# A change to a kernel

A Trainium2 kernel in Tile. Each change is traced through the code before it is run; then its result is given, and at the end why.

## The inputs

From the reference program:

~~~python
D_MODEL = 1024
BATCH = 1
SEQ = 256
DEPTH = 2
N_EVEN = (DEPTH + 1) // 2
N_ODD = DEPTH // 2
D_FF = 2816
FFN_RES = 0.5
NORM_EPS = 1e-6
POOL_WINDOWS = (2, 4, 8, 16)
N_POOL_GROUPS = 4
POOL_WIDTH = D_MODEL // 2
POOL_GROUP = POOL_WIDTH // N_POOL_GROUPS
CONV_WIDTH = D_MODEL // 2
CONV_KERNEL = 31
AB_IN = POOL_WIDTH + 2 * CONV_WIDTH
AB_OUT = POOL_WIDTH + CONV_WIDTH
N_HEADS = 16
HEAD_DIM = 64
ATTN_WIDTH = N_HEADS * HEAD_DIM
N_IDX_HEADS = 8
IDX_DIM = 64
TOPK_MAX = 256
Q_BLOCK = 128
C_SPLITS = (ATTN_WIDTH, ATTN_WIDTH, ATTN_WIDTH, N_IDX_HEADS * IDX_DIM, IDX_DIM, N_IDX_HEADS)
C_IN = sum(C_SPLITS)
REL_BUCKETS = 32
REL_MAX_DIST = 128
kernel_name = 'hybrid_pool_conv_dsa_macaron'
_first_inputs = setup_inputs
~~~

The reference program's inputs, by name, type and shape:

~~~text
x: float32 [1, 256, 1024]
ffn1_norm: float32 [2, 1024]
ffn1_w_gate: float32 [2, 1024, 2816]
ffn1_w_up: float32 [2, 1024, 2816]
ffn1_w_down: float32 [2, 2816, 1024]
mix_norm: float32 [2, 1024]
ffn2_norm: float32 [2, 1024]
ffn2_w_gate: float32 [2, 1024, 2816]
ffn2_w_up: float32 [2, 1024, 2816]
ffn2_w_down: float32 [2, 2816, 1024]
ab_w_in: float32 [1, 1024, 1536]
pool_w: float32 [1, 4, 128, 128]
pool_scale: float32 [1, 512]
conv_w: float32 [1, 31, 512]
conv_b: float32 [1, 512]
conv_ln_g: float32 [1, 512]
conv_ln_b: float32 [1, 512]
ab_w_out: float32 [1, 1024, 1024]
c_w_in: float32 [1, 1024, 3656]
c_w_out: float32 [1, 1024, 1024]
rel_bias: float32 [32, 16]
final_norm: float32 [1024]
~~~

## The kernel

This version passes the check below.

~~~python
from contextlib import ExitStack
import concourse.bass as bass
import concourse.tile as tile
from concourse import mybir
from concourse.masks import make_identity
from concourse._compat import with_exitstack
F32 = mybir.dt.float32
F32R = mybir.dt.float32r
AF = mybir.ActivationFunctionType
ALU = mybir.AluOpType
PSUM = bass.MemoryType.PSUM
DRAM = bass.MemoryType.DRAM
P = 128
SEQ = 256
DM = 1024
NCH = DM // P
NFF = 22
EPS = 1e-6
NEG = -3.0e38
SENT = -3.3e38
BIG = 1.0e30
TOPK = 64
IDX_SCALE = 512.0 ** -0.5
POOL_WINDOWS = (2, 4, 8, 16)
TAPS = 31
LAG = 2
WARM = (11, 3)
AHEAD = 3
ROUNDS = 8
ON_ACT = 6
ZW = 256 + 4 * (ROUNDS - 1)
@with_exitstack
def tile_trunk(ctx: ExitStack, tc: tile.TileContext, d: dict, out: bass.AP):
    nc = tc.nc
    pe = nc.tensor
    act = nc.scalar
    dve = nc.vector
    pool = nc.gpsimd
    cpool = ctx.enter_context(tc.tile_pool(name="consts", bufs=1))
    wpool = ctx.enter_context(tc.tile_pool(name="weights", bufs=1))
    spool = ctx.enter_context(tc.tile_pool(name="state", bufs=1))
    tpool = ctx.enter_context(tc.tile_pool(name="temps", bufs=1))
    pspool = ctx.enter_context(tc.tile_pool(name="psum", bufs=1, space=PSUM))
    dpool = ctx.enter_context(tc.tile_pool(name="scratch", bufs=1, space=DRAM))
    ctx.enter_context(tc.manual_schedule())
    uid = [0]
    def nm(s):
        uid[0] += 1
        return f"{s}_{uid[0]}"
    def bank(tag):
        return pspool.tile([P, 512], F32, tag=tag, name=nm(tag), bufs=1)
    def t1():
        return tpool.tile([P, 256], F32, tag="t1", name=nm("t1"), bufs=8)
    def t15():
        return tpool.tile([P, 384], F32, tag="t15", name=nm("t15"), bufs=6)
    def keep():
        return tpool.tile([P, 384], F32, tag="keep", name=nm("keep"), bufs=4)
    def small(w):
        return tpool.tile([P, w], F32, tag=f"sm{w}", name=nm("sm"), bufs=8)
    def f32(ap):
        return ap.bitcast(F32)
    stream = []
    def add_gu(arr, n, width=256):
        for i in range(n):
            stream.append(("gu", arr, i, width))
    def add_d(arr, i):
        stream.append(("d", arr, i, DM))
    def add_ffn(n):
        gu, dn = d[f"gu{n}"], d[f"dn{n}"]
        for i in range(NFF):
            stream.append(("gu", gu, i, 256))
            if i >= 3:
                add_d(dn, i - 3)
        for i in range(NFF - 3, NFF):
            add_d(dn, i)
    add_ffn(0)
    for i in (0, 1, 2, 3, 5, 4):
        stream.append(("gu", d["ab_in"], i, 256))
    for i in (2, 3, 0, 1, 4, 5, 6, 7):
        add_d(d["ab_out"], i)
    add_ffn(1)
    add_ffn(2)
    add_gu(d["c_qi"], 2)
    add_gu(d["c_kw"], 1, 72)
    for i in range(8):
        add_d(d["c_v"], i)
    add_gu(d["c_qk"], 8)
    for i in range(8):
        add_d(d["c_out"], i)
    add_ffn(3)
    raw_bufs = {"gu": 3, "d": 3}
    hi_bufs = {"gu": 3, "d": 5}
    lo_bufs = {"gu": 3, "d": 5}
    order = {k: [n for n, e in enumerate(stream) if e[0] == k] for k in ("gu", "d")}
    raws, parts = {}, {}
    issued = {"gu": 0, "d": 0}
    begun = {"gu": 0, "d": 0}
    split = {"gu": 0, "d": 0}
    spent = {"gu": 0, "d": 0}
    state = {"used": 0}
    def upcoming(count):
        left = [k for k in ("gu", "d") if count[k] < len(order[k])]
        return sorted(left, key=lambda k: order[k][count[k]])
    def issue():
        while True:
            kinds = [k for k in upcoming(issued) if issued[k] - split[k] < raw_bufs[k]]
            if not kinds:
                return
            kind = kinds[0]
            n = order[kind][issued[kind]]
            _, arr, i, width = stream[n]
            shape = [P, NCH, width] if kind == "gu" else [P, DM]
            raw = wpool.tile(shape, F32, tag=f"raw_{kind}", name=nm("raw"), bufs=raw_bufs[kind])
            if n == 0:
                nc.sync.dma_start(raw[:, 0:4], arr[i, :, 0:4])
                nc.sync.dma_start(raw[:, 4:8], arr[i, :, 4:8])
            else:
                nc.sync.dma_start(raw, arr[i])
            raws[n] = raw
            issued[kind] += 1
    def begin(kind):
        k = order[kind][begun[kind]]
        width = stream[k][3]
        issue()
        begun[kind] += 1
        shape = [P, NCH, width] if kind == "gu" else [P, DM]
        hi = wpool.tile(shape, F32R, tag=f"hi_{kind}", name=nm("hi"), bufs=hi_bufs[kind])
        parts[k] = [hi, None]
        for c in pieces(kind):
            act.copy(hi[:, c], raws[k][:, c])
    def pieces(kind, halves=False):
        if kind == "gu":
            return slice(0, 4), slice(4, 8)
        return (slice(0, 512), slice(512, 1024)) if halves else (slice(None),)
    def pump(n, eng=dve):
        for _ in range(n):
            kinds = [k for k in upcoming(split) if split[k] - spent[k] < lo_bufs[k]]
            if not kinds:
                return False
            kind = kinds[0]
            k = order[kind][split[kind]]
            width = stream[k][3]
            shape = [P, NCH, width] if kind == "gu" else [P, DM]
            if begun[kind] == split[kind]:
                begin(kind)
            hi = parts[k][0]
            lo = wpool.tile(shape, F32R, tag=f"lo_{kind}", name=nm("lo"), bufs=lo_bufs[kind])
            parts[k][1] = lo
            for n, c in enumerate(pieces(kind, eng is None)):
                e = eng or (pool, dve)[n]
                e.tensor_tensor(lo[:, c], raws[k][:, c], f32(hi[:, c]), op=ALU.subtract)
            split[kind] += 1
            issue()
        return True
    def highs(n):
        for _ in range(n):
            assert begun["gu"] - spent["gu"] < hi_bufs["gu"]
            begin("gu")
    def take(kind):
        k = state["used"]
        state["used"] += 1
        assert stream[k][0] == kind, (k, stream[k], kind)
        return k
    def ahead_of(kind):
        k = take(kind)
        while order[kind].index(k) >= begun[kind]:
            highs(1)
        return k
    def weights(kind):
        k = take(kind)
        lows(kind, k)
        return parts[k]
    def lows(kind, k):
        while order[kind].index(k) >= split[kind]:
            assert pump(1), ("no buffer", k, kind)
    def done(kind, n=1):
        spent[kind] += n
    ident = cpool.tile([P, P], F32, name="ident")
    make_identity(nc, ident)
    ones = cpool.tile([P, P], F32, name="ones")
    pool.memset(ones, 1.0 / 512.0)
    mhalf = cpool.tile([P, 2], F32, name="mhalf")
    pool.memset(mhalf, -0.5)
    cpk = cpool.tile([P, 32], F32, name="cpk")
    convb, lng, lnb, pscale = (cpk[:, 4 * i:4 * i + 4] for i in range(4))
    rcount = cpk[:, 16:32]
    escr = dpool.tile([16, 384], F32, name="escr")
    eall = dpool.tile([16, P, 384], F32, name="eall")
    xs = [[spool.tile([P, 512], F32, name=f"x{t}{h}") for h in range(2)] for t in range(2)]
    hT = spool.tile([P, NCH, 2, SEQ], F32R, name="hT")
    def wide_tile():
        return spool.tile([P, 4 * ZW], F32, tag="gain", name=nm("gain"), bufs=1)
    def load_gain(name):
        row = d[name]
        g = wide_tile()
        pool.dma_start(g[:, 0:DM], bass.AP(tensor=row.tensor, offset=row.offset, ap=[[0, P], [1, DM]]))
        return g[:, 0:512], g[:, 512:1024]
    def norm_half(t, half, accs, coef, ss):
        x = xs[t][half]
        if accs is not None:
            dve.scalar_tensor_tensor(x, accs[half], coef, x, op0=ALU.mult, op1=ALU.add)
        junk = tpool.tile([P, 512], F32, tag="bm", name=nm("junk"), bufs=2)
        act.activation(junk, x, AF.Square, scale=1.0 / 32.0, accum_out=ss[:, half:half + 1])
    def norm_apply(t, ss, g):
        ms = small(1)
        dve.scalar_tensor_tensor(ms, ss[:, 0:1], EPS, ss[:, 1:2], op0=ALU.add, op1=ALU.add)
        rstd = small(1)
        pool.tensor_tensor(rstd, ms, mhalf[:, 0:1], op=ALU.pow)
        for half in range(2):
            h = tpool.tile([P, 512], F32, tag="h", name=nm("h"), bufs=4)
            dve.scalar_tensor_tensor(h, xs[t][half], rstd, g[half],
                                     op0=ALU.mult, op1=ALU.mult)
            yield h
    def transpose_half(t, half, hs, tag, lo=True):
        b = bank(tag)
        for q in range(4):
            pe.transpose(b[:, q * P:(q + 1) * P], hs[half][:, q * P:(q + 1) * P], ident)
        ts = slice(t * P, t * P + P)
        bv = b.rearrange("p (c n) -> p c n", c=4)
        hi = hT[:, half * 4:half * 4 + 4, 0, ts]
        act.copy(hi, bv)
        def rest():
            dve.tensor_tensor(hT[:, half * 4:half * 4 + 4, 1, ts], bv, f32(hi), op=ALU.subtract)
        if lo:
            rest()
        return rest
    def preload(func):
        act.activation(small(1), mhalf[:, 0:1], func)
    ATAG = (("a0", "a1"), ("b0", "b1"))
    def narrow_group(dst, w, cols):
        hi, lo = w
        seq = [(hi, c, part) for part in range(2) for c in range(NCH)]
        seq += [(lo, c, 0) for c in range(NCH)]
        for n, (wt, c, part) in enumerate(seq):
            pe.matmul(dst, wt[:, c, cols], hT[:, c, part, :], start=n == 0, stop=n == len(seq) - 1)
    def narrow(tag, w):
        b = bank(tag)
        narrow_group(b[:, 0:256], w, slice(0, P))
        narrow_group(b[:, 256:512], w, slice(P, 2 * P))
        return b
    def paired(tags, w):
        hi, lo = w
        bvs = []
        for q, tag in enumerate(tags):
            cols = slice(q * P, q * P + P)
            b = bank(tag)
            for c in range(NCH):
                pe.matmul(b, hi[:, c, cols], hT[:, c, 0:2, :], start=c == 0, stop=False,
                          skip_group_check=True)
            for c in range(NCH):
                pe.matmul(b[:, 0:256], lo[:, c, cols], hT[:, c, 0, :], start=False,
                          stop=c == NCH - 1, skip_group_check=True)
            bvs.append(b.rearrange("p (l n) -> p l n", l=2))
        return bvs
    def wide(items, finish_b, pumps=True, ahead=2, second=None):
        banks = []
        for n, (k, cols, _) in enumerate(items):
            if n == len(items) - 1:
                finish_b()
            bs = []
            w = parts[k]
            for cs, tag in cols:
                m = cs.stop - cs.start
                b = bank(tag)
                bv = b[:m].rearrange("p (l n) -> p l n", l=2)
                for c in range(NCH):
                    pe.matmul(bv[:, :, 0:P], w[0][:, c, cs], hT[:, c, 0:2, 0:P],
                              start=c == 0, stop=False, skip_group_check=True)
                bs.append((bv, cs))
            banks.append(bs)
        pump(ahead)
        ended = set()
        for n in second or range(len(items)):
            (k, cols, use), bs = items[n], banks[n]
            lows("gu", k)
            w = parts[k]
            for bv, cs in bs:
                for c in range(NCH):
                    pe.matmul(bv[:, :, P:2 * P], w[0][:, c, cs], hT[:, c, 0:2, P:2 * P],
                              start=False, stop=False, skip_group_check=True)
                for c in range(NCH):
                    pe.matmul(bv[:, 0, :], w[1][:, c, cs], hT[:, c, 0, :],
                              start=False, stop=c == NCH - 1, skip_group_check=True)
            before = next(k for k in range(len(items) + 1) if k not in ended)
            ended.add(n)
            done("gu", next(k for k in range(len(items) + 1) if k not in ended) - before)
            use([bv for bv, _ in bs])
            if pumps:
                pump(1)
    def wide_sum(bv, m=P, dst=None):
        t = t1()
        act.copy(t[:m], bv[:, 1, :])
        if dst is None:
            dst = t
        dve.tensor_tensor(dst[:m], bv[:, 0, :], t[:m], op=ALU.add)
        return dst
    def new_split():
        hi = spool.tile([P, SEQ], F32R, tag="kt_hi", name=nm("kh"), bufs=8)
        lo = spool.tile([P, SEQ], F32R, tag="kt_lo", name=nm("kl"), bufs=8)
        return hi, lo
    def down_mm(acc, kt, w, t, half, start, stop):
        ts = slice(t * P, t * P + P)
        hs = slice(half * 512, half * 512 + 512)
        n = 0
        for a, b in ((0, 0), (0, 1), (1, 0)):
            pe.matmul(acc, kt[a][:, ts], w[b][:, hs], start=start and n == 0, stop=stop and n == 2)
            n += 1
    def down_all(accs, kt, w, first):
        for t in range(2):
            for half in range(2):
                down_mm(accs[t][half], kt, w, t, half, first, False)
    def new_accs():
        return [[bank(ATAG[t][h]) for h in range(2)] for t in range(2)]
    def tail(accs, kts, ws, coef, g, units=(1, 1), turn=(0, 1)):
        n = len(kts)
        def mm(t, half, k):
            down_mm(accs[t][half], kts[k], ws[k], t, half, False, k == n - 1)
        ss = small(2)
        for half in range(2):
            for k in range(n):
                mm(0, half, k)
            pump(units[half])
            norm_half(0, half, accs[0], coef, ss)
        ha = list(norm_apply(0, ss, g))
        for k in range(n):
            mm(1, 0, k)
        ssb = small(2)
        for k in range(n):
            mm(1, 1, k)
            if k == turn[0]:
                transpose_half(0, 0, ha, ATAG[0][0])
            elif k == turn[1]:
                rest = transpose_half(0, 1, ha, ATAG[0][1], lo=False)
                norm_half(1, 0, accs[1], coef, ssb)
                rest()
        done("d", n)
        norm_half(1, 1, accs[1], coef, ssb)
        hb = list(norm_apply(1, ssb, g))
        def finish_b():
            for half in range(2):
                transpose_half(1, half, hb, ATAG[1][half])
        return finish_b
    def gate(gv, uv):
        s = t1()
        act.activation(s, gv, AF.Silu)
        m = t1()
        dve.tensor_tensor(m, s, uv, op=ALU.mult)
        hi, lo = new_split()
        act.copy(hi, m)
        dve.tensor_tensor(lo, m, f32(hi), op=ALU.subtract)
        return hi, lo
    def ffn(n, finish_b, gname, final=None, extra=None, first=None):
        kts = [None] * NFF
        T = 4
        def use(i):
            def f(bvs):
                gv = wide_sum(bvs[0])
                uv = wide_sum(bvs[1])
                kts[i] = gate(gv, uv)
            return f
        def hidden(i, tags=None):
            bvs = paired(tags or (("g0", "g1") if i % 2 else ("g2", "g3")), weights("gu"))
            pump(2)
            use(i)(bvs)
            done("gu")
        if finish_b is None:
            kts[0:2] = first
            hidden(2, ("a0", "a1"))
        else:
            tags = [("g0", "g1"), ("g2", "g3"), ("a0", "a1")]
            two = (slice(0, P), slice(P, 2 * P))
            wide([(ahead_of("gu"), list(zip(two, tags[i])), use(i)) for i in range(3)], finish_b)
        g = load_gain(gname)
        accs = None
        for i in range(3, NFF):
            hidden(i)
            if accs is None:
                accs = new_accs()
            if i == 7 and extra is not None:
                extra()
            w = weights("d")
            if i < NFF - 2:
                down_all(accs, kts[i - 3], w, i == 3)
                pump(2)
                done("d")
            elif i == NFF - 2:
                kept = w
            else:
                down_all(accs, kts[i - 4], kept, False)
                pump(2)
                done("d")
                held = [w]
        held += [weights("d") for _ in range(T - 1)]
        kts = kts[NFF - T:]
        if final is None:
            return tail(accs, kts, held, 0.5, g)
        ss = small(2)
        for half in range(2):
            for k in range(T):
                down_mm(accs[0][half], kts[k], held[k], 0, half, False, k == T - 1)
            norm_half(0, half, accs[0], 0.5, ss)
        ha = norm_apply(0, ss, g)
        def store_a(half):
            nc.sync.dma_start(final[0:P, half * 512:half * 512 + 512], next(ha))
        store_a(0)
        ss = small(4)
        dve.memset(ss[:, 3:4], EPS)
        hs = [tpool.tile([P, 512], F32, tag="h", name=nm("h"), bufs=4) for _ in range(2)]
        todo = []
        for n, (half, cols) in enumerate(((0, slice(0, 512)), (1, slice(0, 256)),
                                          (1, slice(256, 512)))):
            if n < 2:
                for k in range(T):
                    down_mm(accs[1][half], kts[k], held[k], 1, half, False, k == T - 1)
            x = xs[1][half][:, cols]
            dve.scalar_tensor_tensor(x, accs[1][half][:, cols], 0.5, x, op0=ALU.mult, op1=ALU.add)
            junk = tpool.tile([P, 512], F32, tag="bm", name=nm("junk"), bufs=2)
            act.activation(junk[:, cols], x, AF.Square, scale=1.0 / 32.0, accum_out=ss[:, n:n + 1])
            todo.append((hs[half][:, cols], x, g[half][:, cols]))
            if n == 0:
                store_a(1)
                dve.tensor_tensor(*todo[0], op=ALU.mult)
        dve.scalar_tensor_tensor(ss[:, 3:4], ss[:, 0:1], ss[:, 3:4], ss[:, 1:2],
                                 op0=ALU.add, op1=ALU.add)
        dve.tensor_tensor(*todo[1], op=ALU.mult)
        ms = small(1)
        dve.tensor_tensor(ms, ss[:, 2:3], ss[:, 3:4], op=ALU.add)
        dve.tensor_tensor(*todo[2], op=ALU.mult)
        rstd = small(1)
        pool.tensor_tensor(rstd, ms, mhalf[:, 0:1], op=ALU.pow)
        act.activation(hs[0], hs[0], AF.Copy, scale=rstd)
        nc.sync.dma_start(final[P:2 * P, 0:512], hs[0])
        dve.tensor_scalar(hs[1], hs[1], rstd, None, op0=ALU.mult)
        act.dma_start(final[P:2 * P, 512:1024], hs[1])
        return None
    packs = {}
    def load_pack(j):
        dg = tpool.tile([P, 4 * ROUNDS, 32], F32, tag="wd", name=nm("wd"), bufs=2)
        pool.dma_start(dg, d["cpack"][j])
        packs[j] = dg
    def mixer_ab(finish_b, gname):
        zs = []
        for j in range(4):
            z = keep()
            pool.memset(z[:, 0:30], 0.0)
            pool.memset(z[:, 286:288], 0.0)
            zs.append(z)
        def glu(j, val, gt):
            s = t1()
            act.activation(s, gt, AF.Sigmoid)
            dve.tensor_tensor(zs[j][:, 30:286], s, val, op=ALU.mult)
            shift_z(j)
        where = {}
        stat = {}
        ys = [None] * 4
        shifted = {}
        def shift_z(j):
            if j % 2:
                tiles = [tpool.tile([P, 768], F32, tag="bm", name=nm("zq"), bufs=2) for _ in range(2)]
            else:
                tiles = [wide_tile()]
            n = 4 // len(tiles)
            for i in range(4):
                dst = tiles[i // n][:, (i % n) * ZW:(i % n) * ZW + ZW]
                shifted[j, i] = dst
                for q in range(4):
                    on_act = (4 * i + q + 1) * ON_ACT // 16 > (4 * i + q) * ON_ACT // 16
                    (act.copy if on_act else dve.tensor_copy)(
                        dst[32 * q:32 * q + 32], zs[j][32 * i:32 * i + 32, q:q + ZW])
        def taps_pe(j, tag):
            where[j] = bank(tag)
            for m in range(ROUNDS):
                for i in range(4):
                    pe.matmul(where[j][32 * i:32 * i + 32, 0:256], packs[j][:, i * ROUNDS + m],
                              shifted[j, i][:, 4 * m:4 * m + 256], start=m == 0,
                              stop=m == ROUNDS - 1, skip_group_check=True)
        def taps_out(j):
            ys[j] = t1()
            dve.tensor_scalar(ys[j], where[j][:, 0:256], convb[:, j:j + 1], None, op0=ALU.add)
            if j == 1:
                stat["sum"] = t1()
            if j:
                dve.tensor_tensor(stat["sum"], stat["sum"] if j > 1 else ys[0], ys[j], op=ALU.add)
        pw = tpool.tile([P, 512], F32, tag="h", name="pw", bufs=4)
        pool.dma_start(pw, d["pool_w"])
        pooled, ms = {}, {}
        def window_sums(gi, u):
            s, n = u, 1
            while n < POOL_WINDOWS[gi]:
                s2 = t15()
                dve.tensor_tensor(s2[:, 2 * n - 1:272], s[:, 2 * n - 1:272],
                                  s[:, n - 1:272 - n], op=ALU.add)
                s, n = s2, 2 * n
            pooled[gi] = (u, s)
        def new_u():
            u = t15()
            dve.memset(u[:, 0:16], 0.0)
            return u
        def windows(first, srcs):
            us = [new_u(), new_u()]
            for src, u in zip(srcs, us):
                act.copy(u[:, 16:272], src)
            for q, u in enumerate(us):
                window_sums(first + q, u)
        def pool_diff(first):
            for gi in (first, first + 1):
                u, s = pooled[gi]
                w = POOL_WINDOWS[gi]
                m = t1()
                dve.scalar_tensor_tensor(m, s[:, 16:272], 1.0 / w, u[:, 16:272],
                                         op0=ALU.mult, op1=ALU.subtract)
                e = small(16)
                dve.tensor_tensor(e[:, 0:w - 1], s[:, 16:15 + w], rcount[:, 0:w - 1], op=ALU.mult)
                dve.tensor_tensor(m[:, 0:w - 1], e[:, 0:w - 1], u[:, 16:15 + w], op=ALU.subtract)
                ms[gi] = m
        kts = []
        def pool_map(first, tag):
            b = bank(tag)
            outs = [b[:, q * 256:q * 256 + 256] for q in range(2)]
            for q, o in enumerate(outs):
                gi = first + q
                pe.matmul(o, pw[:, gi * P:gi * P + P], ms[gi], start=True, stop=True)
            new = [new_split() for _ in outs]
            for q, o in enumerate(outs):
                act.activation(new[q][0], o, AF.Copy, scale=pscale[:, first + q:first + q + 1])
            for q, o in enumerate(outs):
                dve.scalar_tensor_tensor(new[q][1], o, pscale[:, first + q:first + q + 1],
                                         f32(new[q][0]), op0=ALU.mult, op1=ALU.subtract)
            kts.extend(new)
        accs = {}
        ws = []
        left = [4] * 4
        begun = set()
        def out_mm(t, k, halves=(0, 1)):
            if t not in accs:
                accs[t] = [bank(tag) for tag in (("a0", "a1"), ("b0", "b1"))[t]]
            while len(ws) <= k:
                ws.append(weights("d"))
            for half in halves:
                down_mm(accs[t][half], kts[k], ws[k], t, half, (t, half) not in begun, False)
                begun.add((t, half))
                left[k] -= 1
            if left[k] == 0:
                done("d")
        toks = (slice(0, P), slice(P, 2 * P))
        def mean_mm(tag):
            stat["mean"] = bank(tag)[:, 0:256]
            pe.matmul(stat["mean"], ones, stat["sum"], start=True, stop=True)
        def squares():
            cs, sqs = ys, []
            for j in range(4):
                dve.tensor_tensor(cs[j], ys[j], stat["mean"], op=ALU.subtract)
                sq = t15()[:, 0:256]
                act.activation(sq, cs[j], AF.Square)
                sqs.append(sq)
                if j % 2:
                    dve.tensor_tensor(sqs[j - 1], sqs[j - 1], sqs[j], op=ALU.add)
            dve.tensor_tensor(sqs[0], sqs[0], sqs[2], op=ALU.add)
            stat["c"], stat["sq"] = cs, sqs[0]
        def variance(tag):
            var = bank(tag)
            for t in range(2):
                pe.matmul(var[:, t:t + 1], stat["sq"][:, toks[t]], ones[:, 0:1], start=True, stop=True)
            ve = small(2)
            dve.tensor_scalar(ve, var[:, 0:2], EPS, None, op0=ALU.add)
            r = small(2)
            pool.tensor_tensor(r, ve, mhalf, op=ALU.pow)
            stat["r"] = r
        def spread(tag):
            rb = bank(tag)
            for t in range(2):
                pe.matmul(rb[:, toks[t]], stat["r"][:, t:t + 1].to_broadcast([P, P]), ident,
                          start=True, stop=True)
            stat["rb"] = rb
        def swish(t):
            ts = toks[t]
            cs, rb = stat["c"], stat["rb"]
            ss = []
            def lows(j):
                hi, lo = kts[4 + j]
                act.copy(hi[:, ts], ss[j])
                dve.tensor_tensor(lo[:, ts], ss[j], f32(hi[:, ts]), op=ALU.subtract)
            for j in range(4):
                dve.tensor_tensor(cs[j][:, ts], cs[j][:, ts], rb[:, ts], op=ALU.mult)
                s = t1()[:, 0:P]
                act.activation(s, cs[j][:, ts], AF.Silu, scale=lng[:, j:j + 1], bias=lnb[:, j:j + 1])
                ss.append(s)
                if t == 0:
                    kts.append(new_split())
                if j >= LAG:
                    lows(j - LAG)
            for j in range(4 - LAG, 4):
                lows(j)
        def wide_sum2(hi, lo):
            t = t1()
            act.copy(t, lo)
            dve.tensor_tensor(t, hi, t, op=ALU.add)
            return t
        def project(tag):
            b = narrow(tag, weights("gu"))
            done("gu")
            return b[:, 0:256], b[:, 256:512]
        items = []
        def use(bvs):
            val, gt = [wide_sum2(bv[:, 0, :], bv[:, 1, :]) for bv in bvs]
            glu(len(items), val, gt)
            items.append(True)
        tags = [("a0", "a1"), ("g0", "g1"), ("g2", "g3")]
        two = (slice(0, P), slice(P, 2 * P))
        preload(AF.Sigmoid)
        wide([(ahead_of("gu"), list(zip(two, t)), use) for t in tags], finish_b, True, AHEAD)
        taps_pe(0, "b0")
        taps_out(0)
        load_pack(2)
        glu(3, *project("a0"))
        taps_pe(1, "b1")
        taps_out(1)
        load_pack(3)
        pump(1)
        p23 = project("a1")
        windows(2, p23)
        taps_pe(2, "b0")
        pool_diff(2)
        taps_out(2)
        g = load_gain(gname)
        taps_pe(3, "g1")
        taps_out(3)
        preload(AF.Silu)
        last = weights("gu")
        pump(1)
        highs(1)
        b01 = bank("g0")
        p01 = b01[:, 0:256], b01[:, 256:512]
        narrow_group(p01[0], last, slice(0, P))
        pool_map(2, "g3")
        mean_mm("g2")
        narrow_group(p01[1], last, slice(P, 2 * P))
        done("gu")
        squares()
        out_mm(0, 0)
        out_mm(1, 0)
        windows(0, p01)
        highs(1)
        variance("g2")
        out_mm(0, 1)
        pool_diff(0)
        pump(1)
        pool_map(0, "g3")
        out_mm(1, 1)
        spread("g1")
        swish(0)
        pump(1)
        out_mm(0, 2)
        out_mm(1, 2)
        pump(1)
        swish(1)
        out_mm(0, 3)
        out_mm(1, 3)
        accs = [accs[0], accs[1]]
        return tail(accs, kts[4:8], [weights("d") for _ in range(4)], 1.0, g, (0, 0), (1, 2))
    def bias_rows(tag):
        rb = tpool.tile([32, 16], F32, tag="rb", name="rb", bufs=1)
        pool.dma_start(rb, d["rel_bias"])
        oh = t1()
        pool.dma_start(oh[0:32], d["onehot"])
        b = bank(tag)
        pe.matmul(b[0:16, 0:256], rb, oh[0:32], start=True, stop=True)
        e = t15()
        pool.memset(e[0:16], BIG)
        act.mul(e[0:16, 0:256], b[0:16, 0:256], -1.0)
        pool.dma_start(escr, e[0:16])
        for h in range(0, 16, 4):
            pool.dma_start(eall[h:h + 4], bass.AP(tensor=escr.tensor, offset=escr.offset + h * 384,
                                                  ap=[[384, 4], [0, P], [1, 384]]))
    def mixer_c(finish_b, gname):
        qis = [None] * 4
        kw = spool.tile([P, 256], F32, name="kw")
        k2 = spool.tile([P, 256], F32, name="k2")
        wt = spool.tile([P, 16], F32, name="wt")
        def use_qi(i):
            def f(bvs):
                qis[2 * i] = wide_sum(bvs[0])
                qis[2 * i + 1] = wide_sum(bvs[1])
            return f
        def use_kw(bvs):
            wide_sum(bvs[0], 72, kw)
            pool.dma_start(k2[64:128], kw[0:64])
        two = (slice(0, P), slice(P, 2 * P))
        wide([(ahead_of("gu"), list(zip(two, ("g1", "g2"))), use_qi(0)),
              (ahead_of("gu"), list(zip(two, ("g3", "a0"))), use_qi(1)),
              (ahead_of("gu"), [(slice(0, 72), "g0")], use_kw)], finish_b, second=(2, 0, 1))
        g = load_gain(gname)
        vacc = new_accs()
        score = keep()
        def index_weights():
            b = bank("g0")
            for t in range(2):
                pe.transpose(b[:, 8 * t:8 * t + 8], kw[64:72, t * P:t * P + P], ident[64:72, 64:72])
            dve.tensor_scalar(wt, b[:, 0:16], IDX_SCALE, None, op0=ALU.mult)
        def index_heads(hs):
            bs = [bank(f"g{(h + 1) % 4}") for h in hs]
            for qc, kc in ((slice(P, 2 * P), slice(0, 256)), (slice(0, P), slice(0, P))):
                for h, b in zip(hs, bs):
                    rows = slice((h % 2) * 64, (h % 2) * 64 + 64)
                    k = k2 if h % 2 else kw
                    o = slice(0, 256) if kc.stop == 256 else slice(256, 384)
                    pe.matmul(b[:, o], qis[h // 2][rows, qc], k[rows, kc], start=True, stop=True)
            for h, b in zip(hs, bs):
                r = t15()
                act.activation(r, b[:, 0:384], AF.Relu)
                for t, cols in ((1, slice(0, 256)), (0, slice(256, 384))):
                    w = wt[:, 8 * t + h:8 * t + h + 1]
                    if h == 0:
                        dve.tensor_scalar(score[:, cols], r[:, cols], w, None, op0=ALU.mult)
                    else:
                        dve.scalar_tensor_tensor(score[:, cols], r[:, cols], w, score[:, cols],
                                                 op0=ALU.mult, op1=ALU.add)
        for c in range(NCH):
            w = weights("d")
            for t in (1, 0):
                ts = slice(t * P, t * P + P)
                for half in (1, 0):
                    hs = slice(half * 512, half * 512 + 512)
                    for n, (p0, p1) in enumerate(((0, 0), (0, 1), (1, 0))):
                        pe.matmul(vacc[t][half], hT[:, c, p0, ts], w[p1][:, hs],
                                  start=c == 0 and n == 0, stop=c == NCH - 1 and n == 2)
            if c == 0:
                index_weights()
            if c < 4:
                index_heads((2 * c, 2 * c + 1))
            pump(2)
            done("d")
            if c == 3:
                preload(AF.Exp)
                mask = select(score)
        v = [[None, None], [None, None]]
        for t in range(2):
            for half in range(2):
                vt = tpool.tile([P, 512], F32, tag="h", name=nm("v"), bufs=4)
                act.copy(vt, vacc[t][half])
                v[t][half] = vt
        kts = [None] * 8
        qk = {}
        prob = {}
        probT = {}
        def qk_group(j, w, b, which):
            narrow_group(b[:, which * 256:which * 256 + 256], w, slice(which * P, which * P + P))
            r = t1()
            act.mul(r, b[:, which * 256:which * 256 + 256], 1.0 if which else -0.125)
            qk[j, which] = r
        biases = {}
        def load_bias(j):
            m = tpool.tile([P, 2, 384], F32, tag="bm", name=nm("bm"), bufs=2)
            for hh in range(2):
                skew = bass.AP(tensor=eall.tensor, ap=[[383, P], [1, 256]],
                               offset=eall.offset + (2 * j + hh) * P * 384 + 127)
                pool.dma_start(m[:, hh, 0:256], skew)
            biases[j] = m
        def mask_bias(j):
            m = biases[j]
            dve.tensor_tensor(m[:, :, 256:384], m[:, :, P:256],
                              mask[:, None, 256:384].to_broadcast([P, 2, P]), op=ALU.add)
            dve.tensor_tensor(m[:, :, 0:256], m[:, :, 0:256],
                              mask[:, None, 0:256].to_broadcast([P, 2, 256]), op=ALU.add)
        def logits(j, tags):
            q, k = qk[j, 0], qk[j, 1]
            bs = [bank(tag) for tag in tags]
            rows = (slice(0, 64), slice(64, P))
            for b, r in zip(bs, rows):
                pe.matmul(b[:, 0:256], q[r, P:2 * P], k[r, 0:256], start=True, stop=True)
            for b, r in zip(bs, rows):
                pe.matmul(b[:, 256:384], q[r, 0:P], k[r, 0:P], start=True, stop=True)
            span = ((0, slice(256, 384)), (1, slice(0, 256)))
            ns = [t15(), t15()]
            ps = [t15(), t15()]
            los = [small(2), small(2)]
            sms = [small(2), small(2)]
            for hh in range(2):
                for t, cols in span:
                    dve.tensor_tensor_reduce(ns[hh][:, cols], bs[hh][:, cols], biases[j][:, hh, cols],
                                             1.0, 3.0e38, ALU.add, ALU.min, los[hh][:, t:t + 1])
                    act.activation(ps[hh][:, cols], ns[hh][:, cols], AF.Exp, scale=-1.0,
                                   bias=los[hh][:, t:t + 1], accum_out=sms[hh][:, t:t + 1])
            for hh in range(2):
                rv = small(2)
                dve.reciprocal(rv, sms[hh])
                for t, cols in span:
                    dve.tensor_scalar(ps[hh][:, cols], ps[hh][:, cols], rv[:, t:t + 1], None,
                                      op0=ALU.mult)
                prob[j, hh] = ps[hh]
        def transposes(j, tags):
            for hh in range(2):
                b = bank(tags[hh])
                p = prob[j, hh]
                for i, c in enumerate((256, 0, P)):
                    pe.transpose(b[:, i * P:i * P + P], p[:, c:c + P], ident)
                r = t15()
                act.copy(r, b[:, 0:384])
                probT[j, hh] = r
        def values(j, tag):
            b = bank(tag)
            half, c0 = j // 4, (j % 4) * P
            for t, rc, oc in ((0, slice(0, 256), slice(0, 256)),
                              (1, slice(256, 384), slice(P, 256))):
                for hh in range(2):
                    cs = slice(c0 + hh * 64, c0 + hh * 64 + 64)
                    pe.matmul(b[hh * 64:hh * 64 + 64, oc], v[t][half][:, cs], probT[j, hh][:, rc],
                              start=t == 0, stop=t == 1, skip_group_check=True)
            hi, lo = new_split()
            act.copy(hi, b[:, 0:256])
            dve.tensor_tensor(lo, b[:, 0:256], f32(hi), op=ALU.subtract)
            kts[j] = (hi, lo)
        for j in range(2):
            load_bias(j)
        mask_bias(0)
        for s in range(8):
            if s >= 2:
                transposes(s - 2, ("a0", "a1"))
            w = weights("gu")
            b = bank(f"g{s % 2}")
            qk_group(s, w, b, 0)
            if s >= 1:
                logits(s - 1, ("g2", "g3"))
                if s < 7:
                    load_bias(s + 1)
                pump(2 if s == 1 else 1)
                mask_bias(s)
            qk_group(s, w, b if s else bank("g2"), 1)
            done("gu")
            if s >= 2:
                values(s - 2, f"b{s % 2}")
        transposes(6, ("g0", "g2"))
        accs = new_accs()
        def out_all(k):
            down_all(accs, kts[k], weights("d"), k == 0)
            pump(1)
            done("d")
        out_all(0)
        logits(7, ("g2", "g3"))
        out_all(1)
        values(6, "g0")
        out_all(2)
        transposes(7, ("g1", "g2"))
        out_all(3)
        values(7, "g3")
        return tail(accs, kts[4:8], [weights("d") for _ in range(4)], 1.0, g)
    def select(score):
        for c in (P, 256):
            pool.affine_select(score[:, c:c + P], score[:, c:c + P], pattern=[[-1, P]],
                               compare_op=ALU.is_ge, fill=NEG, base=0, channel_multiplier=1)
        cur = score
        spare = [keep(), keep()]
        for r in range(TOPK // 8):
            if r % 2 == 1:
                pump(1, pool)
            nxt = spare[r % 2]
            for cols in (slice(0, 256), slice(256, 384)):
                m8 = small(8)
                dve.max(m8, cur[:, cols])
                dve.match_replace(nxt[:, cols], m8, cur[:, cols], SENT)
            cur = nxt
        mask = keep()
        dve.tensor_scalar(mask, cur, SENT, BIG, op0=ALU.not_equal, op1=ALU.mult)
        return mask
    for t in range(2):
        for half in range(2):
            nc.sync.dma_start(xs[t][half], d["x"][t * P:t * P + P, half * 512:half * 512 + 512])
    issue()
    gcol = cpool.tile([P, NCH], F32, name="gcol")
    act.dma_start(gcol, d["g0c"])
    blank = t1()
    dve.memset(blank, 0.0)
    def warm(n):
        b = bank("g2")
        for _ in range(n):
            pe.matmul(b[:, 0:P], blank[:, 0:P], blank[:, P:2 * P], start=True, stop=True)
    def first_rstd(ss):
        ms = small(1)
        dve.scalar_tensor_tensor(ms, ss[:, 0:1], EPS, ss[:, 1:2], op0=ALU.add, op1=ALU.add)
        rstd = small(1)
        pool.tensor_tensor(rstd, ms, mhalf[:, 0:1], op=ALU.pow)
        return rstd
    def first_scale(t, half, rstd):
        h = tpool.tile([P, 512], F32, tag="h", name=nm("h"), bufs=4)
        dve.tensor_scalar(h, xs[t][half], rstd, None, op0=ALU.mult)
        return h
    tb = [bank(tag) for tag in ("a0", "a1", "b0", "b1")]
    def first_column(c):
        return tb[c % 4][:, (c // 4) * SEQ:(c // 4) * SEQ + SEQ]
    def first_transposes(t, hs):
        for c in range(NCH):
            pe.transpose(first_column(c)[:, t * P:t * P + P],
                         hs[c // 4][:, (c % 4) * P:(c % 4) * P + P], ident)
    def first_split(c):
        gc = gcol[:, c:c + 1]
        act.activation(hT[:, c, 0, :], first_column(c), AF.Copy, scale=gc)
        dve.scalar_tensor_tensor(hT[:, c, 1, :], first_column(c), gc, f32(hT[:, c, 0, :]),
                                 op0=ALU.mult, op1=ALU.subtract)
    preload(AF.Silu)
    warm(WARM[0])
    sums = [small(2), small(2)]
    for t in range(2):
        for half in range(2):
            norm_half(t, half, None, 1.0, sums[t])
    hi = wpool.tile([P, NCH, 256], F32R, tag="hi_gu", name="hi_first", bufs=hi_bufs["gu"])
    lo = wpool.tile([P, NCH, 256], F32R, tag="lo_gu", name="lo_first", bufs=lo_bufs["gu"])
    parts[0] = [hi, lo]
    low, high = slice(0, 4), slice(4, 8)
    gu = (slice(0, P), slice(P, 2 * P))
    def first_hi(w, bs, chunks):
        for c in chunks:
            for b, cs in zip(bs, gu):
                pe.matmul(b, w[:, c, cs], hT[:, c, 0:2, :], start=c == 0, stop=False,
                          skip_group_check=True)
    def first_lo(w, bs, chunks):
        for c in chunks:
            for b, cs in zip(bs, gu):
                pe.matmul(b[:, 0:256], w[:, c, cs], hT[:, c, 0, :], start=False, stop=c == NCH - 1,
                          skip_group_check=True)
    def first_gate(bs):
        bvs = [b.rearrange("p (l n) -> p l n", l=2) for b in bs]
        return gate(wide_sum(bvs[0]), wide_sum(bvs[1]))
    for t in range(2):
        rstd = first_rstd(sums[t])
        hs = [first_scale(t, half, rstd) for half in range(2)]
        first_transposes(t, hs)
        if t == 0:
            warm(WARM[1])
    ba = [bank("g0"), bank("g1")]
    for c in range(NCH):
        first_split(c)
        if c == 1:
            act.copy(hi[:, low], raws[0][:, low])
            dve.tensor_copy(hi[:, high], raws[0][:, high])
    first_hi(hi, ba, range(NCH))
    for part in (low, high):
        dve.tensor_tensor(lo[:, part], raws[0][:, part], f32(hi[:, part]), op=ALU.subtract)
    begun["gu"] = split["gu"] = 1
    state["used"] = 1
    wb = weights("gu")
    bb = [bank("g2"), bank("g3")]
    first_hi(wb[0], bb, range(NCH))
    first_lo(lo, ba, range(NCH))
    done("gu")
    pump(1)
    first = [first_gate(ba)]
    first_lo(wb[1], bb, range(NCH))
    done("gu")
    first.append(first_gate(bb))
    pool.dma_start(cpk, d["cpk"])
    fb = ffn(0, None, "mxn0", first=first, extra=lambda: (load_pack(0), load_pack(1)))
    fb = mixer_ab(fb, "f2n0")
    fb = ffn(1, fb, "f1n1", extra=lambda: bias_rows("g2"))
    fb = ffn(2, fb, "mxn1")
    fb = mixer_c(fb, "f2n1")
    ffn(3, fb, "fin", final=out)
def _bucket_rows(np):
    dist = 255 - np.arange(256)
    dd = np.maximum(dist, 16).astype(np.float32)
    large = 16 + (np.log(dd / np.float32(16)) / np.float32(np.log(8.0)) * np.float32(16)).astype(np.int32)
    b = np.where(dist < 16, dist, np.minimum(large, 31))
    return (np.arange(32)[:, None] == b[None, :]).astype(np.float32)
def kernel(**inputs):
    import numpy as np
    import concourse.bacc as bacc
    from concourse.bass_utils import run_bass_kernel_spmd
    z = {k: np.ascontiguousarray(a) for k, a in inputs.items()}
    def tiles(cols):
        k, m = cols.shape
        return cols.reshape(NCH, P, m).transpose(1, 0, 2)
    def pairs(a, b):
        n = a.shape[1] // P
        ab = np.stack([a.reshape(NCH, P, n, P), b.reshape(NCH, P, n, P)], axis=3)
        return np.ascontiguousarray(ab.transpose(2, 1, 0, 3, 4).reshape(n, P, NCH, 2 * P))
    def twos(a):
        n = a.shape[1] // (2 * P)
        return np.ascontiguousarray(a.reshape(NCH, P, n, 2 * P).transpose(2, 1, 0, 3))
    arrays = {"x": z["x"].reshape(SEQ, DM)}
    n = 0
    for layer in range(2):
        for f in ("ffn1", "ffn2"):
            arrays[f"gu{n}"] = pairs(z[f + "_w_gate"][layer], z[f + "_w_up"][layer])
            arrays[f"dn{n}"] = z[f + "_w_down"][layer].reshape(NFF, P, DM)
            n += 1
        arrays[f"f1n{layer}"] = z["ffn1_norm"][layer]
        arrays[f"mxn{layer}"] = z["mix_norm"][layer]
        arrays[f"f2n{layer}"] = z["ffn2_norm"][layer]
    arrays["g0c"] = arrays.pop("f1n0").reshape(NCH, P).T
    arrays["fin"] = z["final_norm"]
    ab = z["ab_w_in"][0]
    arrays["ab_in"] = np.concatenate([pairs(ab[:, 512:1024], ab[:, 1024:1536]), twos(ab[:, 0:512])])
    arrays["ab_out"] = z["ab_w_out"][0].reshape(8, P, DM)
    c = z["c_w_in"][0]
    arrays["c_qk"] = pairs(c[:, 0:1024], c[:, 1024:2048])
    arrays["c_v"] = np.ascontiguousarray(c[:, 2048:3072]).reshape(8, P, DM)
    arrays["c_qi"] = twos(c[:, 3072:3584])
    arrays["c_kw"] = tiles(c[:, 3584:3656])[None]
    arrays["c_out"] = z["c_w_out"][0].reshape(8, P, DM)
    arrays["pool_w"] = z["pool_w"][0].transpose(1, 0, 2).reshape(P, 512)
    cols = [z[k][0].reshape(4, P).T for k in ("conv_b", "conv_ln_g", "conv_ln_b", "pool_scale")]
    cw = z["conv_w"][0]
    rcount = np.broadcast_to(1.0 / np.arange(1, 17, dtype=np.float32), (P, 16)).astype(np.float32)
    arrays["cpk"] = np.concatenate(cols + [rcount], axis=1)
    pack = np.zeros((4, 4, 32, 4, ROUNDS, 32), np.float32)
    for j in range(4):
        own = np.zeros((4 * ROUNDS, P), np.float32)
        own[:TAPS] = cw[:, P * j:P * j + P]
        own = own.reshape(ROUNDS, 4, 4, 32)
        for c in range(32):
            pack[j, :, c, :, :, c] = own[:, :, :, c].transpose(1, 2, 0)
    arrays["cpack"] = pack.reshape(4, P, 4 * ROUNDS, 32)
    arrays["rel_bias"] = z["rel_bias"]
    arrays["onehot"] = _bucket_rows(np)
    arrays = {k: np.ascontiguousarray(a) for k, a in arrays.items()}
    nc = bacc.Bacc("TRN2", target_bir_lowering=False, num_devices=1, dynamic_dma_scratch_size=4096)
    d = {k: nc.dram_tensor(f"in_{k}", a.shape, mybir.dt.from_np(a.dtype), kind="ExternalInput").ap()
         for k, a in arrays.items()}
    out = nc.dram_tensor("out_y", (SEQ, DM), F32, kind="ExternalOutput").ap()
    with tile.TileContext(nc) as tc:
        tile_trunk(tc, d, out)
    r = run_bass_kernel_spmd(nc, [{f"in_{k}": a for k, a in arrays.items()}], core_ids=[0])
    return r.results[0]["out_y"].reshape(1, SEQ, DM)
~~~

## The check

Each version is built for the chip and then run in the instruction-level simulator with its race detector on. The run must end, and the outputs must be finite and agree with the reference within bounds. A version can fail by a data race, a semaphore race, a deadlock, NaN or inf, wrong values, a read of memory that it has not written, or a refusal by the build. The simulator fills memory that was never written with NaN and refuses most reads of bytes that still belong to an earlier tile. Tile gives a tile its slot at its first write; tiles of one tag take their slots in the order in which the code first writes them, while other ready work may be reordered; a deadlock over slots is found when the kernel is built.

## Change 1, to the kernel above

~~~diff
--- before.py
+++ after.py
@@ -311,7 +311,7 @@
                 down_mm(accs[t][half], kt, w, t, half, first, False)
     def new_accs():
         return [[bank(ATAG[t][h]) for h in range(2)] for t in range(2)]
-    def tail(accs, kts, ws, coef, g, units=(1, 1), turn=(0, 1)):
+    def tail(accs, kts, ws, coef, g, units=(1, 1), turn=(0, 1), between=None):
         n = len(kts)
         def mm(t, half, k):
             down_mm(accs[t][half], kts[k], ws[k], t, half, False, k == n - 1)
@@ -322,6 +322,8 @@
             pump(units[half])
             norm_half(0, half, accs[0], coef, ss)
         ha = list(norm_apply(0, ss, g))
+        if between is not None:
+            between()
         for k in range(n):
             mm(1, 0, k)
         ssb = small(2)
@@ -655,9 +657,9 @@
         pump(1)
         swish(1)
         out_mm(0, 3)
-        out_mm(1, 3)
         accs = [accs[0], accs[1]]
-        return tail(accs, kts[4:8], [weights("d") for _ in range(4)], 1.0, g, (0, 0), (1, 2))
+        return tail(accs, kts[4:8], [weights("d") for _ in range(4)], 1.0, g, (0, 0), (1, 2),
+                    lambda: out_mm(1, 3))
     def bias_rows(tag):
         rb = tpool.tile([32, 16], F32, tag="rb", name="rb", bufs=1)
         pool.dma_start(rb, d["rel_bias"])
@@ -841,9 +843,17 @@
         values(6, "g0")
         out_all(2)
         transposes(7, ("g1", "g2"))
-        out_all(3)
+        w3 = weights("d")
+        def out_last(t):
+            for half in range(2):
+                down_mm(accs[t][half], kts[3], w3, t, half, False, False)
+        out_last(0)
+        pump(1)
         values(7, "g3")
-        return tail(accs, kts[4:8], [weights("d") for _ in range(4)], 1.0, g)
+        def between():
+            out_last(1)
+            done("d")
+        return tail(accs, kts[4:8], [weights("d") for _ in range(4)], 1.0, g, between=between)
     def select(score):
         for c in (P, 256):
             pool.affine_select(score[:, c:c + P], score[:, c:c + P], pattern=[[-1, P]],
~~~

### Trace

1. The diff, in order.
 - `tail` gains `between=None`, and calls it after `ha = list(norm_apply(0, ss, g))`, ahead of `mm(1, 0, k)`.
 - `mixer_ab`: `out_mm(1, 3)` leaves its place and becomes a lambda passed as `between`. It now runs after `accs = [accs[0], accs[1]]` and after four `weights("d")` calls. It touches PSUM tags b0 and b1, `kts[3]`, `ws[3]` and the "d" counters.
 - `mixer_c`: `out_all(3)` becomes `w3 = weights("d")`, `out_last(0)`, `pump(1)`, then `between` with `out_last(1)` and `done("d")`. It touches tags a0, a1, b0, b1, `kts[3]` and the "d" counters.

2. Can five "d" weights be live at once? In `mixer_ab`, let the eight ab_out entries be numbered 0 to 7. `done("d")` has run for 0, 1 and 2, so relative spent is 3. Weight 3 is held because `left[3]` stands at 2 after `out_mm(0, 3)`. `weights("d")` for entry 7 needs split to reach 8. At split 7 the test in `pump` is 7 - 3 = 4 < `lo_bufs["d"]` = 5, so the split goes ahead. Live are 3, 4, 5, 6 and 7, exactly five of five hi and five lo slots. The slots reused are those of weights released earlier, with no accessor behind the new writer. The count closes.

3. Does the raw ring stall? `issue` requires `issued - split < 3`, and each `pump` advances split before calling `issue()`. Raw tiles are read only by the hi and lo writes, not by the held matmuls, so holding weight 3 does not hold a raw slot. No cycle arises here.

4. Same count in `mixer_c`. `out_all(0..2)` give spent 3 relative; `w3` and the four in the `tail` arguments make five. `pump(1)` after `out_last(0)` can only fill what the limits permit, and `tail`'s own `pump(units[half])` finds "d" full and may take "gu" or return False, which is not asserted there. `between` then gives one `done`, and `tail` gives `done("d", n)` with n = 4. Total eight.

5. Are the `mixer_c` sums whole? `out_last(t)` runs `down_mm(accs[t][half], kts[3], w3, t, half, False, False)` for both halves, the same three products per half as `down_all` with `first` False. `accs = new_accs()` is never rebound in that function, so the closure sees the tiles that `out_all(0)` started. t = 0 is summed before `mm(0, ...)` and t = 1 before `mm(1, 0, k)`; the stop comes at k = 3 of `tail`. PE completes matmuls in program order, as the Trainium skill's TensorE page states. This half is equivalent to the old one.

6. Does `kts[3]` survive until `between`? Tag kt_hi has 8 slots and each mixer makes eight pairs; `tail` calls no `new_split`. The next first write of that tag is in the following ffn, after `between` in code order. It survives.

7. Now the lambda in `mixer_ab`, by hand. `out_mm` is a closure over the local name `accs`. When it was called for k = 0 to 2, `accs` was the dict from `accs = {}`. The rebinding `accs = [accs[0], accs[1]]` is in the same scope, so the closure's name now refers to a list of two lists, and the lambda runs afterwards.

8. What does `if t not in accs` give with t = 1? On a dict it tests keys and 1 is present. On the list it compares 1 with `[bank, bank]` twice, both unequal, so `1 not in accs` is True. The body executes: `accs[t] = [bank(tag) for tag in ("b0", "b1")]`. List item assignment at index 1 is legal Python, so nothing raises. Two new PSUM tiles of tags b0 and b1, `bufs=1`, replace the old pair. `tail` received that same list object, so its `accs[1]` is the new pair as well.

9. What is the first access of the new tiles? `down_mm(accs[1][half], kts[3], ws[3], 1, half, (1, half) not in begun, False)`. `(1, 0)` and `(1, 1)` entered `begun` during `out_mm(1, 0)`, so start is False. The first matmul into the new b0 tile is an accumulating one, and so is every later one: `mm(1, half, k)` passes start False too. No line ever starts a group in the new tiles.

10. Whose bytes does that add read? Tag b0 has one slot, so the new tile takes the bank of the old accumulators, whose last accessor is `out_mm(1, 2)`. The Trainium skill's PSUM page says that a matmul without `first_mm` adds where the written bit is set. Those bits were set by k = 0 to 2, so the add consumes partial sums that were written under the earlier tile. On the silicon alone the total could come out whole, since the bank is the same. The check, however, refuses a read of bytes that still belong to an earlier tile, and under the new name nothing was written first.

11. Does any line start or clear the new pair in between? Between the argument list and `between`, `tail` runs `mm(0, ...)`, `norm_half(0, ...)` and `norm_apply(0, ...)`, which touch accs[0], SBUF and small tiles only. No memset or start=True matmul goes to b0 or b1. The question stays open to the failure.

12. Other effects: `len(ws) <= 3` is false, so `ws[3]` is reused; `left[3]` reaches 0 and one `done("d")` runs. Later `transpose_half(1, ...)` takes b0 and b1 after the norm reads, which is ordered.

13. Weighing: weight slots, counters and the `mixer_c` half hold. The `mixer_ab` half certainly swaps in fresh b0 and b1 tiles and accumulates into them without a start, on every schedule. The forecast is a refusal for reading bytes of another tile, met at the first `down_mm` of the lambda. A smaller chance remains that the accumulate is not counted as a read and the physical sums come through, or that the build objects to the unstarted group.

Verdict before the run: it reads memory that it has not written, or goes out of bounds (chance of passing: 10 in 100).

### Result

The version read memory that it had not written, or went out of bounds.

~~~text
RuntimeError: Attempt to read data for psum tensor b0_518_2798 (id: 81) accessed memory that's potentially conflicting with
  - b0_465_2609 (line 51, id: 76)
~~~

## Trying a fix

Steps 7 to 10 found this fault: b0_518_2798 is the tile the late `out_mm(1, 3)` allocates, b0_465_2609 the earlier owner holding the partial sums. The repair must leave `accs` a dict; `tail` only indexes it. `mixer_c` never rebinds its `accs`.

~~~diff
--- before.py
+++ after.py
@@ -658,5 +658,4 @@
         swish(1)
         out_mm(0, 3)
-        accs = [accs[0], accs[1]]
         return tail(accs, kts[4:8], [weights("d") for _ in range(4)], 1.0, g, (0, 0), (1, 2),
                     lambda: out_mm(1, 3))
~~~

With the dict kept, `1 not in accs` is False, so the lambda adds to the b0 and b1 tiles started by `out_mm(1, 0)`, and `tail` reads those same tiles through `accs[1]`. Five "d" weights stay live in five slots in both mixers, and the late `done("d")` restores the counts. The remaining risk is a fault in `mixer_c` that shows in the simulator, which the failed run may not have reached there. Chance of passing: 93 in 100.

The patched version passed the check.

The pass confirms that `accs` left as a dict keeps the late `out_mm(1, 3)` on the tiles that `out_mm(1, 0)` started; the patched version was not run on a chip. A dict is not the only repair: an allocation test in `out_mm` that reads `begun` in place of `accs` would also keep those tiles; that was not run. The patch cures the fault and gives up no part of the change: both deferrals stay. They passed together, so the `mixer_c` hunk was not tested alone. The printed code shows no other such rebinding to mend.

## Why change 1 failed

The deciding rule, that bytes of an earlier tile may not be read, comes from the check and the message. Before the change, every `out_mm` call came ahead of the rebinding, and that order alone protected these lines.

Tags b0 and b1 have one slot each, and the Trainium skill's PSUM page says that a matmul without `first_mm` adds where the written bit is set. On a chip the sums would likely come out whole; not run. As the code reads, the patch changes which tile the late adds name, and not the banks that they reach.

The trace in hindsight. Steps 7 to 11 decided it, and they hold. Recounts agree: five live "d" weights against `lo_bufs["d"]` of 5, and eight c_out weights released in `mixer_c`, three by `out_all`, one by `between` and four by `tail`. The failed run settles the doubt left in step 13: the accumulating matmul does count as a read. The `mixer_c` half, which steps 4 to 6 held sound, stays in the patched version and passed there, together with the `mixer_ab` half.

To carry over. When a call is deferred into a lambda or a nested function, check whether any name its closure reads is rebound before it runs, above all from a dict to a list under an `in` test that decides whether a new PSUM tile is made while a separate set decides `start`.
